# A change to a kernel

A Trainium2 kernel in raw Bass. Each change is traced through the code before it is run; then its result is given, and at the end why.

## The inputs

From the reference program:

~~~python
D_MODEL = 1024
BATCH = 1
SEQ = 128
DEPTH = 1
DEC_BATCH = 1
DEC_SEQ = 512
PAST_LEN = 128
GRID_W = 64
H_ATT = 8
HEAD_DIM = 64
D_ATT = H_ATT * HEAD_DIM
D_HYENA = 512
D_MIX = D_ATT + D_HYENA
D_IN = 3 * D_ATT + 3 * D_HYENA
NA_ROWS = 8
NA_COLS = 16
Q_BLOCK = 128
SHORT_CONV = 3
FILTER_BANDS = 16
EMB_DIM = 1 + 2 * FILTER_BANDS
FILTER_FF = 64
DECAY_TARGET = 1e-2
FAST_DECAY_PCT = 0.3
SLOW_DECAY_PCT = 1.5
MIN_DECAY = math.log(DECAY_TARGET) / SLOW_DECAY_PCT
MAX_DECAY = math.log(DECAY_TARGET) / FAST_DECAY_PCT
N_GROUPS = 4
EXPERTS_PER_GROUP = 4
N_EXPERTS = N_GROUPS * EXPERTS_PER_GROUP
TOP_K = 2
D_EXPERT = 512
N_MOD = 6
EPS = 1e-6
NEG_INF = -1e30
kernel_name = "hybrid_na_hyena_hmoe_diffusion_step"
f32 = jnp.float32
~~~

The reference program's inputs, by name, type and shape:

~~~text
x_prompt: float32 [1, 128, 1024]
x_sample: float32 [1, 512, 1024]
cache_k: float32 [1, 1, 128, 8, 64]
cache_v: float32 [1, 1, 128, 8, 64]
c: float32 [1, 1024]
c_ctx: float32 [1024]
w_ada: float32 [1, 1024, 6144]
b_ada: float32 [1, 6144]
norm1_g: float32 [1, 1024]
w_in: float32 [1, 1024, 3072]
rpb: float32 [1, 8, 15, 31]
conv_w: float32 [1, 3, 1536]
conv_b: float32 [1, 1536]
filt_w1: float32 [1, 33, 64]
filt_b1: float32 [1, 64]
filt_w2: float32 [1, 64, 64]
filt_b2: float32 [1, 64]
filt_w3: float32 [1, 64, 1024]
filt_freq: float32 [1, 64]
hyena_skip: float32 [1, 512]
gnorm_att: float32 [1, 512]
gnorm_hyena: float32 [1, 512]
w_out: float32 [1, 1024, 1024]
norm2_g: float32 [1, 1024]
router_grp_w: float32 [1, 1024, 4]
router_grp_b: float32 [1, 4]
router_exp_w: float32 [1, 1024, 16]
router_exp_b: float32 [1, 16]
w_gate: float32 [1, 16, 1024, 512]
w_up: float32 [1, 16, 1024, 512]
w_down: float32 [1, 16, 512, 1024]
final_g: float32 [1024]
~~~

## The kernel

This version passes the check below. Parts that the changes do not touch are left out, as marked.

~~~python
import math
from contextlib import ExitStack
import numpy as np
import concourse.bass as bass
from concourse import mybir
F32 = mybir.dt.float32
F16 = mybir.dt.float16
F32R = mybir.dt.float32r
I32 = mybir.dt.int32
U32 = mybir.dt.uint32
ALU = mybir.AluOpType
ACT = mybir.ActivationFunctionType
AX = mybir.AxisListType.X
P = 128
D = 1024
KT = D // P
LAT, CTX = 512, 128
TOK = LAT + CTX
NT = TOK // P
CT = NT - 1
H, DH = 8, 64
CH = 512
CB = CH // P
GRID_W, NA_ROWS, NA_COLS = 64, 8, 16
ROWS = LAT // GRID_W
# ... lines 26 to 28 left out
FE = 512
# ... lines 30 to 32 left out
PI_A = float(np.float32(6.28125))
PI_B = float(np.float32(np.float32(1.9353071795e-3) * 1.0))
PI_B = float(np.floor(PI_B * 2 ** 22) / 2 ** 22)
PI_C = float(np.float32(TWO_PI - PI_A - PI_B))
CAP = 128
QW = 1024
HALVES = 2
WQ, WK, WV, WX0, WX1, WVH = range(6)
HY = [WVH, WX1, WX0]
NA_FIRST = 4
# ... lines 43 to 48 stand in the diff
    def add(name, eng, bank=None):
        if bank is None:
            bank = turn[0] % 6
            turn[0] += 1
        jobs.append((name, bank, eng))
    for layer in range(2):
        for i in range(2):
            add((f"mlp{layer + 1}", i), "dve")
        if layer == 0:
            add(("ckT",), "act")
# ... lines 59 to 85 left out
    add(("invp",), "dve")
    for c in "qk":
        for cb in range(CB):
            add((c, cb), "act")
        add((c + "p",), "act")
        if c == "q":
            add(("hst",), "dve")
# ... lines 93 to 108 stand in the diff
        for n in range(2):
            if b < NT:
                add(("wa", b, n), "dve")
                add(("wh", b, n), "dve")
            if n == 0 and b > 1:
                for g in range(2):
                    add(("h2T", b - 2, g), "act")
# ... lines 116 to 119 left out
JOBS = psum_jobs()
JOB = {name: i for i, (name, _, _) in enumerate(JOBS)}
ORD = {}
for _name, _bank, _eng in JOBS:
    ORD[_name] = 1 + sum(1 for n in ORD if JOBS[JOB[n]][2] == _eng)
# ... lines 125 to 130 left out
PROJ = [(w, next(i for i, c in enumerate(CHUNKS) if c == ("win", w))) for w in HY + [WQ, WK, WV]]
WIN_KB = [[167, 171, 140, 178], [182, 186, 190, 194], [167, 171, 140, 178],
          [147, 151, 155, 159], [163, 167, 188, 192], [171, 178, 182, 163]]
HYROW = range(3)
def last_jobs():
    seen, out = 0, []
    for c in CHUNKS:
        if c[0] == "dft":
            out.append(("kf", CT - 1, 1) if seen == 0 else ("uf", CT - 1, 1))
# ... lines 140 to 148 left out
        else:
            out.append({WQ: ("qp",), WK: ("kp",), WV: ("V", NT - 1)}[c[1]])
# ... lines 151 to 153 left out
for _i, _c in enumerate(CHUNKS):
    FIRST_USE.setdefault(_c, []).append(_i)
def program(nc, a, outs):
    ctx = ExitStack()
    with ctx:
        def sb(name, shape, dt=F32):
            return ctx.enter_context(nc.sbuf_tensor(name, shape, dt))
        def sem(name):
            return ctx.enter_context(nc.semaphore(name))
        bank = [ctx.enter_context(nc.psum_tensor(f"bank{i}", [P, 512], F32)) for i in range(8)]
# ... lines 164 to 172 left out
        hT = part("hT", 84, [P, KT, TOK], F32)
        hTh, hTl = part("hTh", 64, [P, KT, TOK]), part("hTl", 84, [P, KT, TOK])
        WP = [[part(f"WP{c}{r}", kb, [P, QW]) for r, kb in enumerate(kbs)] for c, kbs in enumerate(WIN_KB)]
        WH = part("WH", 128, [P, HALVES, 4, QW])
        slot_kb = [0, 16, 32, 48, 164, 180]
        slot = [part(f"slot{i}", kb, [P, 4 * QW], F32)[:, :] for i, kb in enumerate(slot_kb)]
        WL = [part(f"WL{i}", kb, [P, 4, QW]) for i, kb in enumerate(slot_kb)]
        big = sb("big", [P, 198 * KB])
        def at(kb, *shape):
            n = int(np.prod(shape))
            v = big[:, int(kb * KB):int(kb * KB) + n]
            if len(shape) == 1:
                return v
            names = "abcd"[:len(shape)]
            return v.rearrange(f"p ({' '.join(names)}) -> p {' '.join(names)}",
                               **{x: s for x, s in zip(names[1:], shape[1:])})
# ... lines 189 to 191 left out
        zf = at(134, TOK)
        mw3 = at(136.5, 2 * CH)
        mh = [at(140.5, TOK), at(143, TOK)]
        KR, KI = at(147, NT, CH), at(157, NT, CH)
        mtmp = [at(167, TOK), at(169.5, TOK)]
        fbuf = at(172, 2, CH)
        xn = at(178, NT, D)
        UW = 644
# ... lines 200 to 204 left out
        YR, YI = at(188, NT, CH), at(167, NT, CH)
        ytmp = at(140, 2, CH)
        hyoT = at(104, CB, TOK)
        sq = at(178, CB, TOK)
        t1 = at(140, 2, TOK)
        QT, KTt = at(114.25, CB, TOK), at(124.5, CB, TOK)
        V = at(134.75, NT, CH)
# ... lines 212 to 220 stand in the diff
        attT = at(186, CB, TOK)
        gt1 = at(84, 2, D)
        G2 = at(92, 2, D)
        SH2 = [at(180, D), at(100, D)]
        wtmp = at(122.25, 2, 2, 512)
        h2 = at(130.5, 2, D)
        h2T = at(138.5, 2, KT, P)
# ... lines 228 to 239 left out
        ckT = sb("ckT", [P, CB, P])
        craw = at(176, CH)
        cv = at(196, CH)
# ... lines 243 to 253 left out
        maskb = sb("maskb", [P, 3, 3 * NA_COLS])
# ... lines 255 to 262 left out
        rmx = sb("rmx", [P, 4])
        nmx = sb("nmx", [P, 4])
        rsum = sb("rsum", [P, 4])
        rinv = sb("rinv", [P, 4])
# ... lines 267 to 277 left out
        h2_dram = nc.dram_tensor("h2_scratch", [TOK, D], F32).ap()
# ... lines 279 to 303 left out
        mx_ok, p_ok = sem("mx_ok"), sem("p_ok")
        att_rt = sem("att_root")
        pv_ok = sem("pv_ok")
# ... lines 307 to 328 left out
        g2row_in, pn_ok = sem("g2row_in"), sem("probs_normed")
# ... lines 330 to 334 left out
        def full(eng, *name):
            eng.wait_ge(pe_full, JOB[name] + 1)
            return bank[JOBS[JOB[name]][1]]
        def have(eng, *name):
            eng.wait_ge(drained[JOBS[JOB[name]][2]], ORD[name])
        def drain(ins, *name):
            return ins.then_inc(drained[JOBS[JOB[name]][2]], 1)
# ... lines 342 to 348 left out
        def win_low(dve, c, r):
            i = PROJ[c][1]
            dve.wait_ge(wp_high, 4 * c + r + 1)
            dve.tensor_tensor(WL[i % NRING][:, r, :], slot[i % NRING][:, r * QW:(r + 1) * QW],
                              WP[c][r][:, :].bitcast(F32), ALU.subtract).then_inc(wp_low, 1)
# ... lines 354 to 365 left out
        def wait_pv(eng, u):
            if u % H == H - 1:
                full(eng, "o", u // H)
            else:
                eng.wait_ge(pv_ok, u // H * (H - 1) + u % H + 1)
        def turned_h2(act, b):
            for g in range(2):
                bk = full(act, "h2T", b, g)
                if b >= 2:
                    full(act, "rt", b - 2)
                drain(act.copy(h2T[:, b % 2, 4 * g:4 * g + 4, :].rearrange("p a b -> p (a b)"), bk[:, :]), "h2T", b, g)
# ... lines 377 to 442 left out
        def _(pool):
# ... lines 444 to 449 left out
            link(pool.affine_select(out=ident[:, :], in_=ident[:, :], compare_op=ALU.not_equal, fill=1.0,
                                    base=0, pattern=[[-1, P]], channel_multiplier=1))
            link(pool.memset(ones[:, :], 1.0))
            link(pool.affine_select(out=tri[:, :], in_=ones[:, :], compare_op=ALU.is_gt, fill=0.0,
                                    base=0, pattern=[[1, P]], channel_multiplier=-1))
# ... lines 455 to 459 left out
            pool.dma_start(maskb[:, :, :], a["maskb"]).then_inc(in_small, 16)
            have(pool, "invp")
            have(pool, "hst")
            for r in range(ROWS):
                pool.dma_start(base[r * NA_COLS:(r + 1) * NA_COLS].rearrange("p h r c -> p h (r c)"),
                               a["rpb"][:, :, (NA_ROWS - 1 - r) * 3 * NA_COLS:(2 * NA_ROWS - 1 - r) * 3 * NA_COLS])\
                    .then_inc(in_base, 16)
            link(pool.memset(Tm, 0.0))
            pool.wait_ge(in_small, 5 * 16)
            pool.wait_ge(in_base, 16 * ROWS)
            def load_modulations():
                for q in m_out:
                    pool.wait_ge(q, 8 * (N_ADA - NA_FIRST))
                have(pool, "V", NT - 1)
                full(pool, "hst")
                for c in range(2):
                    for dst, v, s_in in ((gt1[:, c, :], 2, gt1_in), (G2[:, c, :], 4, g2_in), (SH2[c], 3, sh2_in)):
                        pool.dma_start(dst, m_dram[c:c + 1, v * D:(v + 1) * D].rearrange("a n -> (a n)")
                                       .partition_broadcast(P)).then_inc(s_in, 16)
            for u in range(CT * H):
                b, h = u // H, u % H
                if u >= 3:
                    have(pool, "s", u - 3)
                kts = key_tiles(b)
                kind = 0 if b == 0 else 2 if b == CT - 1 else 1
# ... lines 485 to 494 stand in the diff
            def store_h2(b):
                pool.wait_ge(h2_ok, b + 1)
                pool.dma_start(h2_dram[b * P:(b + 1) * P, :], h2[:, b % 2, :]).then_inc(h2_out[b % 2], 16)
            pool.wait_ge(gt1_in, 32)
            pool.wait_ge(in_x, 32)
            for b in range(NT):
                for n in range(2):
                    i = 2 * b + n
                    have(pool, "wh", b, n)
                    w = wtmp[:, i % 2, 0, :]
                    link(pool.tensor_tensor(w, w, gt1[:, b // CT, n * 512:(n + 1) * 512], ALU.mult))
# ... lines 506 to 539 left out
            def results(table):
                for t in range(NT):
                    for k, buf in enumerate((ya, yb)):
# ... lines 543 to 550 left out
            for t in range(NT):
                pool.wait_ge(f_b, t + 1)
                pool.tensor_tensor(yb[:, t, :], yb[:, t, :], gt2[:, t // CT, :], ALU.mult).then_inc(f_c, 1)
        @block.scalar
        def _(act):
# ... lines 556 to 572 left out
            for layer in range(2):
                act.wait_ge(sin_arg, layer + 1)
                act.activation(mh[layer][0:FF, :], mtmp[0][0:FF, :], ACT.Sin).then_inc(sin_ok, 1)
                if layer == 0:
                    b = full(act, "ckT")
                    drain(act.copy(ckT[:, :, :].rearrange("p a b -> p (a b)"), b[:, :]), "ckT")
# ... lines 579 to 585 left out
            act.activation(ss[:, 1, :], ss[:, 0, :], ACT.Sqrt, bias=epsb[:, :]).then_inc(x_rt, 1)
            for kt in range(NT):
                for ri, K in enumerate((KR, KI)):
                    b = full(act, "kf", kt, ri)
                    drain(act.copy(K[:, kt, :], b[:, :]), "kf", kt, ri)
                if kt == 0:
                    act.wait_ge(x_rs, 1)
                act.activation(xn[:, kt, :], x[:, kt, :], ACT.Copy, scale=ss[:, 2, kt:kt + 1]).then_inc(xn_ok, 1)
# ... lines 594 to 596 left out
            for k in range(KT):
                have(act, "xT", k)
                act.copy(hTh[:, k, 0:LAT], hT[:, k, 0:LAT]).then_inc(hTh_ok, 1)
            full(act, "xTp", 1)
            win_high(act, 0, 3)
            have(act, "xTp", 1)
            act.copy(hTh[:, :, LAT:TOK], hT[:, :, LAT:TOK]).then_inc(hTh_ok, 1)
            for c in range(3):
                for cb in range(CB):
# ... lines 606 to 610 left out
                    dst = ustrip[:, cb, 1:1 + LAT].rearrange("p (r b c) -> p b r c", r=ROWS, c=NA_COLS)
                    drain(act.copy(dst, b[:, :].rearrange("p (b r c) -> p b r c", r=ROWS, c=NA_COLS)), "hy", c, cb)
# ... lines 613 to 617 left out
                drain(act.copy(ustrip[:, :, LAT + 2:LAT + 2 + CTX],
                               b[:, :].rearrange("p (a n) -> p a n", n=CTX)), "hyp", c)
                have(act, "hyp", c)
                for cb in range(CB):
                    dst = (z[:, cb], ctmp[:, cb % 2], x0[:, cb])[c][:, 0:UW - 3]
                    if c == 1 and cb >= 2:
                        act.wait_ge(z_ok, cb - 1)
                    act.activation(dst, ustrip[:, cb, 1:UW - 2], ACT.Identity, scale=cwb[:, HYROW[c], cb, 1:2],
                                   bias=cwb[:, HYROW[c], cb, 3:4]).then_inc(tap_ok, 1)
            for t in range(NT):
                b = full(act, "zT", t)
                drain(act.copy(zt[:, t, :], b[:, :]), "zT", t)
# ... lines 630 to 633 left out
            for j in range(NA_FIRST, N_ADA):
                have(act, "ada", j)
# ... lines 636 to 646 left out
                act.wait_ge(hyo_ok, CB)
                act.activation(sq[:, cb, :], hyoT[:, cb, :], ACT.Square).then_inc(hsq_ok, 1)
            full(act, "invp")
            for r in range(4):
                win_high(act, 4, r)
            act.wait_ge(hsq_ok, CB)
            for cb in range(CB):
# ... lines 654 to 660 stand in the diff
                    if ch == "k" and cb < 3:
                        full(act, "hst")
                        win_high(act, 5, cb)
                b = full(act, ch + "p")
                if ch == "k":
                    win_high(act, 5, 3)
                drain(act.activation(dst[:, :, LAT:TOK], b[:, :].rearrange("p (a n) -> p a n", n=CTX), ACT.Copy,
                                     scale=scale), ch + "p")
            for t in range(NT):
                b = full(act, "V", t)
                drain(act.copy(V[:, t, :], b[:, :]), "V", t)
            b = full(act, "nk")
            drain(act.copy(nkb, b[:, :]), "nk")
            have(act, "nk")
            act.dma_start(outs["v"], V[:, CT, :]).then_inc(kv_out, 16)
            act.dma_start(outs["k"], nkb).then_inc(kv_out, 16)
# ... lines 677 to 686 stand in the diff
                b = full(act, "pt", u)
                if u >= 2:
                    wait_pv(act, u - 2)
                drain(act.copy(PT[:, u % 2, 0:nk, :].rearrange("p a b -> p (a b)"), b[:, 0:nk * P]), "pt", u)
# ... lines 691 to 703 stand in the diff
            have(act, "ast", NT - 1)
            act.activation(ss[:, 4, :], ss[:, 3, :], ACT.Sqrt, scale=1.0 / CH, bias=epsb[:, :]).then_inc(att_rt, 1)
            for b in range(NT + 2):
                if b > 1:
                    turned_h2(act, b - 2)
                if b < NT:
                    act.wait_ge(wt2_ok, 2 * b + 2)
                    link(act.activation(sqd, x[:, b, :], ACT.Square, scale=1.0 / 32.0, accum_out=ss[:, 0, b:b + 1]))
                    act.activation(ss[:, 1, b:b + 1], ss[:, 0, b:b + 1], ACT.Sqrt, bias=epsb[:, :]).then_inc(n_rt, 1)
            act.wait_ge(route_e, 1)
            act.activation(R[:, 1, :, 0:NG], R[:, 0, :, 0:NG], ACT.Exp).then_inc(route_a, 1)
            act.wait_ge(route_e, 2)
            act.activation(R[:, 9, :, 0:1], R[:, 8, :, 0:1], ACT.Exp).then_inc(route_a, 1)
# ... lines 717 to 722 left out
            def rows_high(n):
                for g in range(2):
                    act.wait_ge(xgT_full, n * 2 + (g + 1))
                    act.copy(xgTh[:, 4 * g:4 * g + 4, :].rearrange("p a b -> p (a b)"), bank[g][:, :]).then_inc(xh_ok, 1)
            def step(p, i, s, m=None):
# ... lines 728 to 734 left out
                if m != NE:
                    act.wait_ge(used[0], n * 4 + 4)
                    wait_past(act, hid_ok, n)
                    act.activation(sil, bank[2][:, :], ACT.Silu).then_inc(sil_ok, 1)
                if m != 0:
                    act.wait_ge(hidT_full, n)
                    act.copy(hidTh[:, :, :].rearrange("p a b -> p (a b)"), bank[4][:, :]).then_inc(hh_ok, 1)
# ... lines 742 to 748 left out
                if m != 0:
                    act.wait_ge(used[2], n * 4)
                    wait_past(act, y_out[1 - s], (n - 1 - (1 - s)) * 8)
                    act.copy(yout[:, 1 - s, 0:512], bank[5][:, :]).then_inc(y_cpA, 1)
# ... lines 753 to 772 left out
            for t in range(NT + 1):
                if t < NT:
                    act.wait_ge(yab_in[t], 32)
                    act.activation(ya[:, t, :], ya[:, t, :], ACT.Copy, scale=wts[:, 0, t:t + 1]).then_inc(f_a, 1)
                if t > 0:
# ... lines 778 to 780 left out
                    act.activation(ss[:, 1, q:q + 1], ss[:, 0, q:q + 1], ACT.Sqrt, bias=epsb[:, :]).then_inc(f_rt, 1)
        @block.vector
        def _(dve):
# ... lines 784 to 790 left out
            def ada(j):
# ... lines 792 to 799 left out
                drain(dve.tensor_tensor(m, b[0:2, :], b_buf[r][:, j % 2, :], ALU.add), "ada", j)
# ... lines 801 to 805 left out
            for layer in range(2):
# ... lines 807 to 809 left out
                for i, (lo, hi) in enumerate(((0, LAT), (LAT, TOK))):
                    b = full(dve, f"mlp{layer + 1}", i)
                    drain(dve.tensor_scalar(v[:, lo:hi], b[0:FF, 0:hi - lo], mlp_c[:, layer:layer + 1], mlp_c[:, 2:3],
# ... lines 813 to 821 left out
            for t in range(NT):
                b = full(dve, "filt", t, 0)
                drain(dve.tensor_tensor(fbuf[:, 0, :], b[:, :], dec[:, t, :], ALU.mult), "filt", t, 0)
                b = full(dve, "filt", t, 1)
                drain(dve.scalar_tensor_tensor(out=fbuf[:, 1, :], in0=b[:, :], scalar=bmask[:, t:t + 1],
# ... lines 827 to 829 left out
                dve.tensor_tensor(d_flt[:, t, :], fbuf[:, 0, :], fbuf[:, 1, :], ALU.subtract).then_inc(filt_ok, 1)
# ... lines 831 to 837 left out
            drain(dve.scalar_tensor_tensor(out=mcol[:, 0], in0=mc[:, 1], scalar=1.0,
# ... lines 839 to 846 left out
            def input_low(k):
                dve.wait_ge(hTh_ok, k + 1)
                part = (slice(None), k, slice(0, LAT)) if k < KT else (slice(None), slice(None), slice(LAT, TOK))
                dve.tensor_tensor(hTl[part], hT[part], hTh[part].bitcast(F32), ALU.subtract).then_inc(hTl_ok, 1)
            for k in range(KT):
                b = full(dve, "xT", k)
                drain(dve.tensor_scalar(hT[:, k, 0:LAT], b[:, :], mcol[:, 0, k, 0:1], mcol[:, 1, k, 0:1],
# ... lines 854 to 856 left out
            for g in range(2):
# ... lines 858 to 862 left out
                drain(ins, "xTp", g)
# ... lines 864 to 869 left out
            for c in range(3):
# ... lines 871 to 873 left out
                for cb in range(CB):
                    n += 1
                    dst = (z[:, cb], ctmp[:, cb % 2], x0[:, cb])[c][:, 0:UW - 3]
                    w = cwb[:, HYROW[c], cb, :]
                    dve.wait_ge(tap_ok, n)
                    link(dve.scalar_tensor_tensor(out=dst, in0=ustrip[:, cb, 0:UW - 3], scalar=w[:, 0:1], in1=dst,
                                                  op0=ALU.mult, op1=ALU.add))
                    dve.scalar_tensor_tensor(out=dst, in0=ustrip[:, cb, 2:UW - 1], scalar=w[:, 2:3], in1=dst,
                                             op0=ALU.mult, op1=ALU.add).then_inc(conv_ok, 1)
                    dve.wait_ge(conv_ok, n)
                    if c == 1:
                        dve.tensor_tensor(z[:, cb, 0:UW - 3], z[:, cb, 0:UW - 3], dst, ALU.mult).then_inc(z_ok, 1)
            for kt in range(NT):
                re, im = full(dve, "uf", kt, 0), None
                yr, yi = YR[:, kt, :], YI[:, kt, :]
                if kt == 0:
                    have(dve, "kf", NT - 1, 1)
                link(dve.tensor_tensor(yr, re[:, :], KR[:, kt, :], ALU.mult))
                drain(dve.tensor_tensor(yi, re[:, :], KI[:, kt, :], ALU.mult), "uf", kt, 0)
                im = full(dve, "uf", kt, 1)
                link(dve.tensor_tensor(ytmp[:, 0, :], im[:, :], KI[:, kt, :], ALU.mult))
                drain(dve.tensor_tensor(ytmp[:, 1, :], im[:, :], KR[:, kt, :], ALU.mult), "uf", kt, 1)
                have(dve, "uf", kt, 1)
                link(dve.tensor_tensor(yr, yr, ytmp[:, 0, :], ALU.subtract))
# ... lines 898 to 906 left out
            for cb in range(CB):
                b = full(dve, "inv", cb)
                drain(dve.scalar_tensor_tensor(out=t1[:, cb % 2, 0:LAT], in0=z[:, cb, 0:LAT], scalar=chn[:, 0, cb:cb + 1],
                                               in1=b[:, :], op0=ALU.mult, op1=ALU.add), "inv", cb)
                have(dve, "inv", cb)
                nat = "p (r b c) -> p r b c"
                link(dve.tensor_tensor(hyoT[:, cb, 0:LAT].rearrange(perm, r=ROWS, c=NA_COLS),
                                       t1[:, cb % 2, 0:LAT].rearrange(nat, r=ROWS, c=NA_COLS),
                                       x0[:, cb, 0:LAT].rearrange(nat, r=ROWS, c=NA_COLS), ALU.mult))
            b = full(dve, "invp")
            for cb in range(CB):
                ins = dve.scalar_tensor_tensor(out=t1[:, cb % 2, cb // 2 * P:cb // 2 * P + P], in0=z[:, cb, LAT + 1:LAT + 1 + CTX],
                                               scalar=chn[:, 0, cb:cb + 1], in1=b[:, cb * P:(cb + 1) * P],
                                               op0=ALU.mult, op1=ALU.add)
            drain(ins, "invp")
            have(dve, "invp")
            for cb in range(CB):
                dve.tensor_tensor(hyoT[:, cb, LAT:TOK], t1[:, cb % 2, cb // 2 * P:cb // 2 * P + P],
                                  x0[:, cb, LAT + 1:LAT + 1 + CTX], ALU.mult).then_inc(hyo_ok, 1)
# ... lines 926 to 929 left out
                win_low(dve, 4, r)
            b = full(dve, "hst")
            drain(dve.tensor_copy(ss[:, 5, :], b[:, 0:NT]), "hst")
            have(dve, "hst")
            dve.tensor_copy(rsh[:, 1, :], ss[:, 5, :]).then_inc(hrt, 1)
            for r in range(4):
                win_low(dve, 5, r)
# ... lines 937 to 959 stand in the diff
                    dve.wait_ge(osq_ok, b - 1)
                r = oraw[:, b % 2]
                drain(dve.tensor_copy(r.rearrange("p a n -> p (a n)"), bk[:, :]), "o", b)
                if b == 0:
                    dve.wait_ge(kv_out, 32)
                have(dve, "o", b)
                dve.tensor_tensor(attT[:, :, b * P:(b + 1) * P], r, chn[:, 2, :].unsqueeze(2).broadcast_to([P, CB, P]),
                                  ALU.mult).then_inc(att_ok, 1)
            def out_sums(b):
                dve.wait_ge(osq_ok, b + 1)
                if b >= 2:
                    full(dve, "ast", b - 2)
                link(dve.tensor_tensor(osq[:, 0:2, :], osq[:, 0:2, :], osq[:, 2:4, :], ALU.add))
                dve.tensor_tensor(osum[:, b % 2, :], osq[:, 0, :], osq[:, 1, :], ALU.add).then_inc(osum_ok, 1)
# ... lines 974 to 990 stand in the diff
            link(dve.reciprocal(rsh[:, 1, :], ss[:, 6, :]))
            dve.wait_ge(att_rt, 2)
            link(dve.reciprocal(rsh[:, 0, :], ss[:, 4, :]))
            def modulated(b):
                c = b // CT
                dve.wait_ge(n_rt, b + 1)
                link(dve.reciprocal(ss[:, 2, b:b + 1], ss[:, 1, b:b + 1]))
# ... lines 998 to 1003 left out
            def logits(b):
                bk = full(dve, "rt", b)
                drain(dve.tensor_tensor(lg[:, b, :], bk[:, 0:NG + NE], rb[:, :], ALU.add), "rt", b)
# ... lines 1007 to 1009 left out
            for b in range(NT):
                for n in range(2):
                    i = 2 * b + n
                    w = wtmp[:, i % 2, 0, :]
                    bk = full(dve, "wa", b, n)
                    if i >= 2:
                        dve.wait_ge(wt2_ok, i - 1)
                    drain(dve.tensor_scalar(w, bk[:, :], rsh[:, 0, b:b + 1], None, ALU.mult), "wa", b, n)
                    have(dve, "wa", b, n)
                    bk = full(dve, "wh", b, n)
                    drain(dve.scalar_tensor_tensor(out=w, in0=bk[:, :], scalar=rsh[:, 1, b:b + 1], in1=w,
# ... lines 1021 to 1028 left out
            have(dve, "rt", NT - 1)
# ... lines 1030 to 1035 left out
            def first_max(val, mx, out, tmp, low):
                link(dve.tensor_reduce(mx, val, AX, ALU.max))
                link(dve.tensor_tensor(out, val, over4(mx), ALU.is_equal))
                link(dve.scalar_tensor_tensor(out=tmp, in0=out, scalar=-float(NG),
                                              in1=iota[:, 0:NG].unsqueeze(1).broadcast_to([P, NT, NG]),
# ... lines 1041 to 1045 left out
            dve.tensor_tensor(r4(0), gl, over4(r1(2)), ALU.subtract).then_inc(route_e, 1)
# ... lines 1047 to 1053 left out
            dve.tensor_tensor(r1(8), r1(12), r1(2), ALU.subtract).then_inc(route_e, 1)
# ... lines 1055 to 1060 left out
            bk = full(dve, "rank")
            rk = R[:, 10]
            drain(dve.tensor_copy(rk, bk[:, 0:NT * NE].rearrange("p (t e) -> p t e", e=NE)), "rank")
# ... lines 1064 to 1070 left out
            def numbers(n, s):
                dve.wait_ge(idx_full, n + 1)
                wait_past(dve, xg_in[s], (n - s) * 8)
                dve.tensor_copy(idx[:, s:s + 1], bank[7][:, 0:1]).then_inc(idx_ok, 1)
# ... lines 1075 to 1081 left out
            def low_parts(w, n, s):
                for r in range(4):
                    dve.wait_ge(high_ok[w], n * 4 + (r + 1))
                    dve.tensor_tensor(WL[3 * s + w][:, r, :], quarter(s, w, r),
                                      WH[:, high_half(w, s), r, :].bitcast(F32), ALU.subtract).then_inc(low_ok[w], 1)
            def step(p, i, s, m=None):
# ... lines 1088 to 1099 left out
                if m != NE:
# ... lines 1101 to 1103 left out
                    dve.tensor_tensor(hid, sil, bank[3][:, :], ALU.mult).then_inc(hid_ok, 1)
# ... lines 1105 to 1109 left out
                if m != 0:
                    dve.wait_ge(used[2], n * 4)
                    wait_past(dve, y_out[1 - s], (n - 1 - (1 - s)) * 8)
                    dve.tensor_copy(yout[:, 1 - s, 512:1024], bank[6][:, :]).then_inc(y_cpD, 1)
            def rest_of_routing():
# ... lines 1115 to 1132 left out
                bk = full(dve, "total")
                drain(dve.tensor_reduce(R[:, 12, 0, 0:1], bk[:, 0:NE], AX, ALU.max), "total")
# ... lines 1135 to 1170 left out
        def _(pe):
            def open_bank(*name):
                j = JOB[name]
                prev = [q for q in range(j) if JOBS[q][1] == JOBS[j][1]]
                if prev:
                    have(pe, *JOBS[prev[-1]][0])
                return bank[JOBS[j][1]]
            def close(ins):
                ins.then_inc(pe_full, 1)
            def group(out, terms, start=True):
                for i, (l, r) in enumerate(terms):
                    ins = pe.matmul(out, l, r, start=(i == 0), stop=(i == len(terms) - 1))
                return ins
# ... lines 1184 to 1187 left out
            def turn(out, src):
                return pe.transpose(out, src, ident[:, :])
# ... lines 1190 to 1268 left out
            def win_parts(c, k, lo, hi):
                cols = slice(k % 2 * 512 + lo, k % 2 * 512 + hi)
# ... lines 1271 to 1273 left out
            def project(job, jobp, c):
                for cb in range(CB):
                    b = open_bank(*job, cb)
                    close(split_group(b[:, :], [(win_parts(c, k, cb * P, (cb + 1) * P), input_parts(k, 0, LAT))
                                                for k in range(KT)], c if cb == 0 else None))
                b = open_bank(*jobp)
                pe.wait_ge(hTl_ok, KT + 1)
                for cb in range(CB):
                    ins = split_group(b[:, cb * P:(cb + 1) * P],
                                      [(win_parts(c, k, cb * P, (cb + 1) * P), input_parts(k, LAT, TOK))
                                       for k in range(KT)])
                close(ins)
# ... lines 1286 to 1288 left out
            for t in range(NT):
                b = open_bank("zT", t)
                lo = t * P if t < CT else LAT + 1
                for cb in range(CB):
                    ins = turn(b[:, cb * P:(cb + 1) * P], z[:, cb, lo:lo + P])
                close(ins)
            have(pe, "zT", NT - 1)
            F = chunk(("dft",), 1).rearrange("p (a t k) -> p a t k", a=2, k=LAT)
            for kt in range(NT):
                for ri in range(2):
                    b = open_bank("uf", kt, ri)
                    if kt < CT:
                        close(group(b[:, :], [(F[:, ri, t, kt * P:(kt + 1) * P], zt[:, t, :]) for t in range(CT)]))
                    else:
                        close(pe.matmul(b[:, :], dftp[:, ri, :], zt[:, CT, :], start=True, stop=True))
# ... lines 1304 to 1306 left out
            F = chunk(("idft",)).rearrange("p (a t k) -> p a t k", a=2, k=LAT)
            for cb in range(CB):
                b = open_bank("inv", cb)
                close(group(b[:, :], [(Y[:, kt, cb * P:(cb + 1) * P], F[:, ri, kt, :])
                                      for ri, Y in enumerate((YR, YI)) for kt in range(CT)]))
            b = open_bank("invp")
            for cb in range(CB):
                ins = group(b[:, cb * P:(cb + 1) * P], [(Y[:, CT, cb * P:(cb + 1) * P], dftp[:, 2 + ri, :])
                                                        for ri, Y in enumerate((YR, YI))])
            close(ins)
            project(("q",), ("qp",), 3)
            b = open_bank("hst")
# ... lines 1319 to 1321 left out
            close(ins)
            project(("k",), ("kp",), 4)
            for t in range(NT):
                b = open_bank("V", t)
                close(split_group(b[:, :], [(input_parts(k, t * P, (t + 1) * P), win_parts(5, k, 0, 512))
                                            for k in range(KT)], 5 if t == 0 else None))
            have(pe, "kp")
            b = open_bank("nk")
            for cb in range(CB):
                ins = turn(b[:, cb * P:(cb + 1) * P], KTt[:, cb, LAT:TOK])
# ... lines 1332 to 1382 stand in the diff
            pe.wait_ge(att_ok, NT)
            def route(b):
                pe.wait_ge(h2_ok, b + 1)
                for g in range(2):
                    bk = open_bank("h2T", b, g)
                    for j in range(4):
                        ins = turn(bk[:, j * P:(j + 1) * P], h2[:, b % 2, (4 * g + j) * P:(4 * g + j + 1) * P])
                    close(ins)
                have(pe, "h2T", b, 1)
                bk = open_bank("rt", b)
                close(group(bk[:, 0:NG + NE], [(h2T[:, b % 2, k, :], rw[:, k, :]) for k in range(KT)]))
            pe.wait_ge(in_small, 80)
            for b in range(NT):
                for n in range(2):
                    for job, src, k0 in (("wa", attT, 0), ("wh", hyoT, CB)):
                        bk = open_bank(job, b, n)
                        close(group(bk[:, :], [(src[:, cb, b * P:(b + 1) * P], Ws[n][:, k0 + cb, :])
# ... lines 1400 to 1406 left out
            bk = open_bank("rank")
            pe.matmul(bk[:, 0:NT * NE], tri[:, :], A, start=True, stop=False)
            for q in range(NT - 1):
                ins = pe.matmul(bk[:, (q + 1) * NE:NT * NE], ones[:, :],
                                A[:, q, :].unsqueeze(1).broadcast_to([P, NT - 1 - q, NE]), start=False, stop=q == NT - 2)
            close(ins)
            bk = open_bank("total")
            close(group(bk[:, 0:NE], [(ones[:, :], A[:, t, :]) for t in range(NT)]))
            have(pe, "rank")
            def numbers(n, s):
                pe.wait_ge(sel_ok, n + 1)
                wait_past(pe, idx_ok, n)
                group(bank[7][:, 0:1], [(sel[:, s, t, :], tid[:, t:t + 1]) for t in range(NT)]).then_inc(idx_full, 1)
            def turn_rows(n, s):
                pe.wait_ge(xg_in[s], (n - s) * 8 + 16)
                wait_past(pe, xl_ok, n * 2)
                for g in range(2):
                    for j in range(4):
                        ins = turn(bank[g][:, j * P:(j + 1) * P], xg[:, s, (4 * g + j) * P:(4 * g + j + 1) * P])
                    ins.then_inc(xgT_full, 1)
            def step(p, i, s, m=None):
# ... lines 1428 to 1430 left out
                for w, freed in ((0, sil_ok), (1, hid_ok)):
# ... lines 1432 to 1434 left out
                    for r in range(4):
                        pe.wait_ge(low_ok[w], n * 4 + (r + 1))
                        for k in range(2):
                            cols = slice(k * FE, (k + 1) * FE)
                            ins = products(bank[2 + w][:, :], (xgTh[:, 2 * r + k, :], xgTl[:, 2 * r + k, :]),
# ... lines 1440 to 1450 left out
                if m != 0:
# ... lines 1452 to 1454 left out
                    for f in range(FE // P):
                        pe.wait_ge(low_ok[2], (n - 1) * 4 + (f + 1))
                        for half in range(2):
                            cols = slice(half * 512, (half + 1) * 512)
                            ins = products(bank[5 + half][:, :], (hidTh[:, f, :], hidTl[:, f, :]),
                                           (WH[:, high_half(2, 1 - s), f, cols], WL[3 * (1 - s) + 2][:, f, cols]),
                                           f == 0, f == 3)
                        ins.then_inc(used[2], 1)
            def turn_hidden(n):
                pe.wait_ge(hid_ok, n)
                wait_past(pe, hl_ok, n - 1)
                for f in range(FE // P):
                    ins = turn(bank[4][:, f * P:(f + 1) * P], hid[:, f * P:(f + 1) * P])
                ins.then_inc(hidT_full, 1)
            def one_pass(p):
# ... lines 1470 to 1472 left out
                have(pe, "total")
# ... lines 1474 to 1480 left out
def constants():
    f = np.float32
    feats, decs = [], []
    lo, hi = math.log(1e-2) / 1.5, math.log(1e-2) / 0.3
    deltas = np.abs(np.linspace(lo, hi, CH))
    fb = np.linspace(1e-4, 15, 16)[:, None]
    for L in (LAT, CTX):
        t = np.linspace(0.0, 1.0, L)[None, :]
        w = 2.0 * np.pi * np.arange(L)[None, :] / L
        feats.append(np.concatenate([t, np.cos(fb * w), -np.sin(fb * w)], axis=0))
        decs.append(np.exp(-t.T * deltas[None, :]))
    bmask = np.ones((P, NT))
    bmask[0, 0] = bmask[0, CT] = 0.0
    def transforms(L):
        n, k = np.arange(L)[:, None], np.arange(L)[None, :]
        th = np.pi * ((2 * k + 1) * n % (4 * L)) / (2 * L) * 1.0
        th = 2 * np.pi * ((2 * k + 1) * n % (4 * L)) / (4 * L)
        return np.cos(th), -np.sin(th)
    def tiles(m):
        return m.reshape(-1, P, m.shape[1]).transpose(1, 0, 2)
    c, s = transforms(LAT)
    dft = np.stack([np.stack([tiles(c), tiles(s)], 1).reshape(P, -1),
# ... lines 1503 to 1509 stand in the diff
            cs = min(max(qc - NA_COLS // 2, 0), GRID_W - NA_COLS)
            kc = (b - 1) * NA_COLS + np.arange(3 * NA_COLS)
            maskb[p, kind, (kc >= cs) & (kc < cs + NA_COLS)] = 0.0
    return {
        "zf": np.concatenate(feats, 1).astype(f), "dec": np.concatenate(decs, 0).astype(f),
        "bmask": bmask.astype(f), "dft": dft.astype(f), "dftp": dftp.astype(f), "maskb": maskb.astype(f),
        "iota": np.tile(np.arange(P, dtype=np.float16), (P, 1)),
        "tid": (np.arange(NT)[None, :] * P + np.arange(P)[:, None]).astype(np.float16),
    }
def kernel(**inp):
    import concourse.bacc as bacc
    from concourse.bass_utils import run_bass_kernel_spmd
    g = {k: np.asarray(v) for k, v in inp.items()}
    def cols(v):
        return v.reshape(-1, P).T
    latent = g["x_sample"][0].reshape(ROWS, CT, NA_COLS, D).transpose(1, 0, 2, 3).reshape(LAT, D)
    taps = np.stack([*g["conv_w"][0], g["conv_b"][0]], 0)
    padded = np.pad(g["rpb"][0], ((0, 0), (0, 0), (NA_COLS, NA_COLS)))
    shifted = np.stack([padded[:, :, NA_COLS - 1 - c:4 * NA_COLS - 1 - c] for c in range(NA_COLS)], 0)
    arrays = {
        "x": np.concatenate([latent, g["x_prompt"][0]], 0),
        "cond": np.stack([cols(g["c"][0]), cols(g["c_ctx"])], 2),
        "ck": g["cache_k"][0, 0].reshape(CTX, CH), "cv": g["cache_v"][0, 0].reshape(CTX, CH),
        "w_ada": g["w_ada"][0], "b2": np.broadcast_to(g["b_ada"], (2, 6 * D)), "w_in": g["w_in"][0],
        "w_out": g["w_out"][0], "w_gate": g["w_gate"][0], "w_up": g["w_up"][0], "w_down": g["w_down"][0],
        "g1c": cols(g["norm1_g"][0]), "g2r": np.broadcast_to(g["norm2_g"], (2, D)), "fg": g["final_g"],
        "cwb": np.stack([taps[:, (c - WX0) * CH:(c - WX0 + 1) * CH].reshape(4, CB, P).transpose(2, 1, 0) for c in HY], 1),
        "chn": np.stack([cols(g["hyena_skip"][0]), cols(g["gnorm_hyena"][0]), cols(g["gnorm_att"][0])], 1),
        "w1": g["filt_w1"][0], "w2": g["filt_w2"][0], "w3": g["filt_w3"][0],
        "mlp_c": np.stack([g["filt_b1"][0], g["filt_b2"][0], g["filt_freq"][0]], 1),
        "rw": np.concatenate([g["router_grp_w"][0], g["router_exp_w"][0]], 1),
        "rb": np.concatenate([g["router_grp_b"][0], g["router_exp_b"][0]], 0),
        "rpb": shifted.reshape(NA_COLS, H, -1),
# ... lines 1543 to 1546 left out
    for name, v in arrays.items():
        v = np.ascontiguousarray(v)
        sent["in_" + name] = v
        a[name] = nc.dram_tensor("in_" + name, v.shape, mybir.dt.from_np(v.dtype), kind="ExternalInput").ap()
    shapes = {"y": (TOK, D), "k": (CTX, CH), "v": (CTX, CH)}
    outs = {n: nc.dram_tensor("out_" + n, s, F32, kind="ExternalOutput").ap() for n, s in shapes.items()}
# ... lines 1553 to 1555 left out
    ys = y[:LAT].reshape(CT, ROWS, NA_COLS, D).transpose(1, 0, 2, 3).reshape(1, LAT, D)
    kv = (1, 1, CTX, H, DH)
    return y[LAT:].reshape(1, CTX, D), ys, r["out_k"].reshape(kv), r["out_v"].reshape(kv)
~~~

## The check

Each version is built for the chip and then run in the instruction-level simulator with its race detector on. The run must end, and the outputs must be finite and agree with the reference within bounds. A version can fail by a data race, a semaphore race, a deadlock, NaN or inf, wrong values, a read of memory that it has not written, or a refusal by the build. The simulator fills memory that was never written with NaN and refuses most reads of bytes that still belong to an earlier tile. The race detector takes semaphore waits and drains, with what follows from them, as order. Queue order serves between TensorE's matmuls and transposes, except in the row-tile case below; on another engine it does not order a compute instruction's write after an earlier compute instruction's read, whatever the distance. It also counts as data races, when nothing orders them, two engines on one PSUM bank and 32-partition quadrant, reads included; two matmuls from different row tiles of one tiling mode into one bank and quadrant; and two Pool instructions in which different Q7 cores both read or both write the same 16 partitions, the cores being counted from each operand's start partition. A wait on an engine's compute instruction covers its earlier compute instructions. Most reads of SBUF or PSUM bytes last written under another tensor's name are refused, padding included.

## Change 1, to the kernel above

~~~diff
--- before.py
+++ after.py
@@ -43,6 +43,9 @@
 N_ADA = 12
 def key_tiles(b):
     return [t for t in (b - 1, b, b + 1) if 0 <= t < CT] if b < CT else []
+PAIRS = H // 2
+def heads(v):
+    return 2 * v, 2 * v + 1
 def psum_jobs():
     jobs = []
     turn = [0]
@@ -93,16 +96,17 @@
     for t in range(NT):
         add(("V", t), "act")
     add(("nk",), "act")
-    units = [(b, h) for b in range(NT) for h in range(H)]
-    for u in range(-2, len(units) + 1):
-        if u + 2 < len(units):
-            add(("s", u + 2), "dve", (u + 2) % 3)
-        if 0 <= u < len(units):
-            add(("pt", u), "act", 3 + u % 3)
-        if u >= 1 and (u - 1) % H == H - 1:
-            add(("o", (u - 1) // H), "dve", 6)
-        if u - 1 >= H and (u - 1) % H == 3:
-            add(("ast", (u - 1) // H - 1), "dve", 7)
+    for v in range(-1, PAIRS * NT + 1):
+        if v + 1 < PAIRS * NT:
+            for u in heads(v + 1):
+                add(("s", u), "dve", u % 4)
+        if v >= 1 and v % PAIRS == 0:
+            add(("o", v // PAIRS - 1), "dve", 6)
+        if v > PAIRS and v % PAIRS == 2:
+            add(("ast", v // PAIRS - 1), "dve", 7)
+        if 0 <= v < PAIRS * NT:
+            for u in heads(v):
+                add(("pt", u), "act", 4 + u % 2)
     add(("ast", NT - 1), "dve", 7)
     turn[0] = 0
     for b in range(NT + 2):
@@ -212,9 +216,9 @@
         nkb = at(188, CH)
         base = at(145, H, NA_ROWS, 3 * NA_COLS)
         Tm = at(157, 3, 512)
-        pr = at(164, 2, 512)
-        PT = at(168, 2, 4, P)
-        sc = at(172, 2, 512)
+        pr = at(0, 4, 512)
+        PT = at(8, 2, 4, P)
+        sc = at(48, 4, 512)
         oraw = at(176, 2, CB, P)
         osq = at(184, CB, P)
         osum = at(163, 2, P)
@@ -485,10 +489,10 @@
                 for j, t in enumerate(kts):
                     dt = t - b + 1
                     out = Tm[:, u % 3, P * (1 + j):P * (2 + j)].rearrange("p (r c) -> p r c", c=NA_COLS)
-                    in0 = base[:, h, :, dt * NA_COLS:(dt + 1) * NA_COLS]
-                    in1 = maskb[:, kind, dt * NA_COLS:(dt + 1) * NA_COLS].unsqueeze(1)\
+                    in1 = base[:, h, :, dt * NA_COLS:(dt + 1) * NA_COLS]
+                    in0 = maskb[:, kind, dt * NA_COLS:(dt + 1) * NA_COLS].unsqueeze(1)\
                         .broadcast_to([P, NA_ROWS, NA_COLS])
-                    last = pool.tensor_tensor(out, in0, in1, ALU.add)
+                    last = pool.tensor_tensor(out, in0, in1, ALU.subtract)
                 last.then_inc(tm_ok, 1)
                 if u == 3:
                     load_modulations()
@@ -654,7 +658,7 @@
                 act.activation(hyoT[:, cb, :], hyoT[:, cb, :], ACT.Copy, scale=chn[:, 1, cb:cb + 1]).then_inc(hg_ok, 1)
             have(act, "invp")
             act.dma_start(cv, a["cv"]).then_inc(in_ctx, 16)
-            for ch, dst, scale in (("q", QT, DH ** -0.5), ("k", KTt, 1.0)):
+            for ch, dst, scale in (("q", QT, -DH ** -0.5), ("k", KTt, 1.0)):
                 for cb in range(CB):
                     b = full(act, ch, cb)
                     drain(act.activation(dst[:, cb, 0:LAT], b[:, :], ACT.Copy, scale=scale), ch, cb)
@@ -677,10 +681,10 @@
             def exps(u):
                 b, h = u // H, u % H
                 n = P * (1 + len(key_tiles(b)))
-                act.wait_ge(mx_ok, u + 1)
-                if u >= 2:
-                    full(act, "pt", u - 2)
-                act.activation(pr[:, u % 2, 0:n], sc[:, u % 2, 0:n], ACT.Exp, bias=nmx[:, u % 4:u % 4 + 1],
+                have(act, "s", u)
+                if u >= 4:
+                    full(act, "pt", u - 4)
+                act.activation(pr[:, u % 4, 0:n], sc[:, u % 4, 0:n], ACT.Exp, bias=nmx[:, u % 4:u % 4 + 1], scale=-1.0,
                                accum_out=rsum[:, u % 4:u % 4 + 1]).then_inc(p_ok, 1)
             def probs_turned(u):
                 nk = 1 + len(key_tiles(u // H))
@@ -691,13 +695,15 @@
             def att_squares(b):
                 have(act, "o", b)
                 act.activation(osq, oraw[:, b % 2], ACT.Square).then_inc(osq_ok, 1)
-            exps(0)
-            for u in range(NT * H):
-                if u + 1 < NT * H:
-                    exps(u + 1)
-                probs_turned(u)
-                if u % H == 1 and u > H:
-                    att_squares(u // H - 1)
+            for v in range(-1, PAIRS * NT):
+                if v + 1 < PAIRS * NT:
+                    for u in heads(v + 1):
+                        exps(u)
+                if v >= 0:
+                    for u in heads(v):
+                        probs_turned(u)
+                if v > PAIRS and v % PAIRS == 0:
+                    att_squares(v // PAIRS - 1)
             act.wait_ge(hrt, 1)
             act.activation(ss[:, 6, :], ss[:, 5, :], ACT.Sqrt, scale=1.0 / CH, bias=epsb[:, :]).then_inc(att_rt, 1)
             att_squares(NT - 1)
@@ -937,23 +943,20 @@
             def scores(u):
                 b = full(dve, "s", u)
                 n = P * (1 + len(key_tiles(u // H)))
-                if u >= 2:
-                    dve.wait_ge(p_ok, u - 1)
+                if u >= 4:
+                    dve.wait_ge(p_ok, u - 3)
                 if u < CT * H:
                     dve.wait_ge(tm_ok, u + 1)
                 else:
                     dve.wait_ge(tm_ok, CT * H)
-                drain(dve.tensor_tensor_reduce(sc[:, u % 2, 0:n], b[:, 0:n], Tm[:, u % 3, 0:n], 1.0, -3.0e38,
-                                               ALU.add, ALU.max, rmx[:, u % 4:u % 4 + 1]), "s", u)
-                have(dve, "s", u)
-                dve.tensor_scalar(nmx[:, u % 4:u % 4 + 1], rmx[:, u % 4:u % 4 + 1], -1.0, None, ALU.mult)\
-                   .then_inc(mx_ok, 1)
+                drain(dve.tensor_tensor_reduce(sc[:, u % 4, 0:n], b[:, 0:n], Tm[:, u % 3, 0:n], 1.0, 3.0e38,
+                                               ALU.add, ALU.min, nmx[:, u % 4:u % 4 + 1]), "s", u)
             def normed(u):
                 n = P * (1 + len(key_tiles(u // H)))
                 c = slice(u % 4, u % 4 + 1)
                 dve.wait_ge(p_ok, u + 1)
                 link(dve.reciprocal(rinv[:, c], rsum[:, c]))
-                dve.tensor_scalar(pr[:, u % 2, 0:n], pr[:, u % 2, 0:n], rinv[:, c], None, ALU.mult).then_inc(pn_ok, 1)
+                dve.tensor_scalar(pr[:, u % 4, 0:n], pr[:, u % 4, 0:n], rinv[:, c], None, ALU.mult).then_inc(pn_ok, 1)
             def out_tile(b):
                 bk = full(dve, "o", b)
                 if b >= 2:
@@ -974,17 +977,19 @@
             def stat(b):
                 bk = full(dve, "ast", b)
                 drain(dve.tensor_copy(ss[:, 3, b:b + 1], bk[:, b:b + 1]), "ast", b)
-            for u in range(-2, NT * H + 1):
-                if u + 2 < NT * H:
-                    scores(u + 2)
-                if u >= -1 and u + 1 < NT * H:
-                    normed(u + 1)
-                if u >= 1 and (u - 1) % H == H - 1:
-                    out_tile((u - 1) // H)
-                if u - 1 >= H and (u - 1) % H == 2:
-                    out_sums((u - 1) // H - 1)
-                if u - 1 >= H and (u - 1) % H == 3:
-                    stat((u - 1) // H - 1)
+            for v in range(-1, PAIRS * NT + 1):
+                if v + 1 < PAIRS * NT:
+                    for u in heads(v + 1):
+                        scores(u)
+                if v >= 1 and v % PAIRS == 0:
+                    out_tile(v // PAIRS - 1)
+                if v > PAIRS and v % PAIRS == 2:
+                    stat(v // PAIRS - 1)
+                if v + 1 < PAIRS * NT:
+                    for u in heads(v + 1):
+                        normed(u)
+                if v > PAIRS and v % PAIRS == 1:
+                    out_sums(v // PAIRS - 1)
             out_sums(NT - 1)
             stat(NT - 1)
             dve.wait_ge(att_rt, 1)
@@ -1332,51 +1337,61 @@
             close(ins)
             have(pe, "V", NT - 1)
             pe.wait_ge(in_ctx, 32)
-            def scores(u):
-                b, h = u // H, u % H
-                hp, pair = h % 2 * DH, h // 2
-                bk = open_bank("s", u)
-                q = QT[hp:hp + DH, pair, b * P:(b + 1) * P]
-                kc = ckT[hp:hp + DH, pair, :] if b < CT else KTt[hp:hp + DH, pair, LAT:TOK]
-                ins = pe.matmul(bk[:, 0:P], q, kc, start=True, stop=True)
+            def scores(v):
+                b, pair = v // PAIRS, v % PAIRS
                 kts = key_tiles(b)
+                for u in heads(v):
+                    hp = u % 2 * DH
+                    bk = open_bank("s", u)
+                    kc = ckT[hp:hp + DH, pair, :] if b < CT else KTt[hp:hp + DH, pair, LAT:TOK]
+                    ins = pe.matmul(bk[:, 0:P], QT[hp:hp + DH, pair, b * P:(b + 1) * P], kc, start=True, stop=True)
+                    if not kts:
+                        close(ins)
                 if kts:
-                    ins = pe.matmul(bk[:, P:P * (1 + len(kts))], q,
-                                    KTt[hp:hp + DH, pair, kts[0] * P:(kts[-1] + 1) * P], start=True, stop=True)
-                close(ins)
+                    for u in heads(v):
+                        hp = u % 2 * DH
+                        bk = bank[JOBS[JOB[("s", u)]][1]]
+                        close(pe.matmul(bk[:, P:P * (1 + len(kts))], QT[hp:hp + DH, pair, b * P:(b + 1) * P],
+                                        KTt[hp:hp + DH, pair, kts[0] * P:(kts[-1] + 1) * P], start=True, stop=True))
             def turn_probs(u):
                 bk = open_bank("pt", u)
                 pe.wait_ge(pn_ok, u + 1)
                 for j in range(1 + len(key_tiles(u // H))):
-                    ins = turn(bk[:, j * P:(j + 1) * P], pr[:, u % 2, j * P:(j + 1) * P])
+                    ins = turn(bk[:, j * P:(j + 1) * P], pr[:, u % 4, j * P:(j + 1) * P])
                 close(ins)
-            def values(u):
-                b, h = u // H, u % H
-                cols = slice(h * DH, (h + 1) * DH)
-                hp, pair = h % 2 * DH, h // 2
-                if h == 0:
+            def values(v):
+                b, pair = v // PAIRS, v % PAIRS
+                if pair == 0:
                     open_bank("o", b)
-                have(pe, "pt", u)
-                vs = [cv[:, cols]] if b < CT else [V[:, CT, cols]]
-                vs += [V[:, t, cols] for t in key_tiles(b)]
-                ins = group(bank[6][hp:hp + DH, pair * P:(pair + 1) * P], [(v, PT[:, u % 2, j, :]) for j, v in enumerate(vs)])
-                if h == H - 1:
-                    close(ins)
-                else:
-                    ins.then_inc(pv_ok, 1)
+                have(pe, "pt", 2 * v + 1)
+                kts = key_tiles(b)
+                for j in range(1 + len(kts)):
+                    for u in heads(v):
+                        h = u % H
+                        cols = slice(h * DH, (h + 1) * DH)
+                        hp = h % 2 * DH
+                        w = V[:, kts[j - 1], cols] if j else cv[:, cols] if b < CT else V[:, CT, cols]
+                        ins = pe.matmul(bank[6][hp:hp + DH, pair * P:(pair + 1) * P], w, PT[:, u % 2, j, :],
+                                        start=j == 0, stop=j == len(kts))
+                        if j == len(kts):
+                            if h == H - 1:
+                                close(ins)
+                            else:
+                                ins.then_inc(pv_ok, 1)
             def att_stat(b):
                 bk = open_bank("ast", b)
                 pe.wait_ge(osum_ok, b + 1)
                 close(pe.matmul(bk[:, b:b + 1], osum[:, b % 2, :], ones[:, 0:1], start=True, stop=True))
-            for u in range(-2, NT * H + 1):
-                if u + 2 < NT * H:
-                    scores(u + 2)
-                if 0 <= u < NT * H:
-                    turn_probs(u)
-                if u >= 1:
-                    values(u - 1)
-                if u - 1 >= H and (u - 1) % H == 3:
-                    att_stat((u - 1) // H - 1)
+            for v in range(-1, PAIRS * NT + 1):
+                if v + 1 < PAIRS * NT:
+                    scores(v + 1)
+                if v >= 1:
+                    values(v - 1)
+                if v > PAIRS and v % PAIRS == 2:
+                    att_stat(v // PAIRS - 1)
+                if 0 <= v < PAIRS * NT:
+                    for u in heads(v):
+                        turn_probs(u)
             att_stat(NT - 1)
             Ws = [chunk(("wout", n)).rearrange("p (k n) -> p k n", n=512) for n in range(2)]
             pe.wait_ge(hg_ok, CB)
@@ -1503,7 +1518,7 @@
                     np.stack([tiles(c.T / LAT), tiles(s.T / LAT)], 1).reshape(P, -1)])
     c, s = transforms(CTX)
     dftp = np.stack([c, s, c.T / CTX, s.T / CTX], 1)
-    maskb = np.full((P, 3, 3 * NA_COLS), -1e30)
+    maskb = np.full((P, 3, 3 * NA_COLS), 1e30)
     for kind, b in enumerate((0, 1, LAT // P - 1)):
         for p in range(P):
             qc = b * NA_COLS + p % NA_COLS
~~~

### Trace

1. The hunks in the diff's order.
- `PAIRS = 4` and `heads(v)` are new.
- `psum_jobs`: the attention order goes by pairs. "s" takes banks 0..3, "pt" takes banks 4..5, "o" bank 6 and "ast" bank 7.
- Scratch: `pr` is at 0 KB with 4 slots, `PT` at 8 KB, `sc` at 48 KB with 4 slots.
- Pool: `Tm` becomes mask minus base.
- ACT: the `QT` scale turns negative. `exps` waits on "s", uses 4 slots and `scale=-1.0`. The loop goes by `v`, with a new condition for `att_squares`.
- DVE: `scores` takes a minimum straight into `nmx`, and `mx_ok` is gone. `normed` uses 4 slots and the loop is new.
- PE: `scores(v)` and `values(v)` interleave two heads, and the loop is new.
- `maskb` is filled with +1e30.

2. Does the job list match the PE closes? For each `v` PE runs `scores(v + 1)`, `values(v - 1)`, `att_stat`, then `turn_probs`. The list adds s, o, ast, pt. At v=-1 it has s0, s1. At v=4 it has s10, s11, "o" 0, pt8, pt9; PE closes "o" 0 in `values(3)` on h=7. At v=6 "ast" 0 stands before pt12 and pt13 on both sides. At v=20 "o" 4 comes, and then "ast" 4. `pe_full` values agree. The DVE drains run s, o, ast in each trip, which matches `ORD`.

3. Row tiles. The head pair reads partitions 0..63 and 64..127, so it uses two row tiles. Do they meet in one bank? `u % 4` gives the two heads different banks. A bank always keeps the same parity of head, and `open_bank` waits for the drain of u-4. The second matmul of a head (columns from P) has `start=True` and clears bits only; the first one's group is already complete, so its data stay. No conflict arises.

4. `values`: two groups are interleaved in bank 6, at output partitions 0..63 and 64..127. The Trainium skill's PSUM page states that the zero region is the bank times the quadrants written, so one head's `start` does not clear the other's bits. Earlier pairs use other columns and are finished. `pv_ok` gets 7 increments per block, in head order, which is what `wait_pv` counts. `have(pe, "pt", 2 * v + 1)` covers both heads, because ACT drains them in order.

5. Signs. `QT` is negated, so the bank holds -s. `Tm` is 1e30 or 0 minus base, and zero in the first 128 columns. `sc` = -(s+base) or about 1e30, and its minimum is -(max). `Exp(-sc + nmx)` gives exp(s+base-max), and masked entries go to 0. The initial 3.0e38 suits a minimum. The values are right.

6. Four-slot reuse. `scores(u)` writes `sc[u%4]` and `nmx[u%4]` after `dve.wait_ge(p_ok, u - 3)`, which is the completion of exp u-4. `exps(u)` writes `pr` and `rsum` after `full(act, "pt", u - 4)`. That needs `pn_ok` u-3, so the reciprocal of u-4 has read `rsum`. `rinv` is rewritten after `p_ok` u+1, which follows from the same chain. `PT[u%2]` waits on `wait_pv(u - 2)`. Pool rewrites `Tm` slots after `have(pool, "s", u - 3)`. With `mx_ok` removed, `have(act, "s", u)` covers `nmx`, because the same instruction produces it. All of these are ordered.

7. Space. `pr` takes 4*512*4 = 8 KB (0..8), `PT` 4 KB (8..12), and `sc` 8 KB (48..56). They lie over slot 0 (0..16) and slot 3 (48..64). Which chunks occupy those slots during attention, and what loads them next, depends on `CHUNKS` and on load code that is left out. PE reaches the first attention scores after `have(pe, "V", NT - 1)`, so the projections have been read. The wout slots cannot be placed from the printed lines. This stays open.

8. The squares. Who feeds `out_sums(0)`? DVE's condition is `if v > PAIRS and v % PAIRS == 1: out_sums(v // PAIRS - 1)`. The first hit is v=5, b=0, and it runs `dve.wait_ge(osq_ok, 1)`. `osq_ok` is raised in `att_squares`, once per call. ACT calls it under `if v > PAIRS and v % PAIRS == 0`, in `range(-1, 20)`. At v=4 the test `4 > 4` is false. At v=8 it calls `att_squares(1)`, at v=12 `att_squares(2)`, at v=16 `att_squares(3)`, and after the loop `att_squares(4)`. Block 0 is never squared. The removed lines had `u % H == 1 and u > H`, which at u=9 gave block 0. So there are four calls where five are needed.

9. Can the first call, at ACT v=8, still release DVE v=5?
- DVE v=4: `scores(10)`, `scores(11)`, `out_tile(0)`, normed 10 and 11.
- DVE v=5: `scores(12)`, `scores(13)`, normed 12 and 13, then the wait for `osq_ok` >= 1, with the count at 0.
- ACT v=5: `exps(12)` and `exps(13)` pass, then `probs_turned(10)` and `probs_turned(11)`.
- ACT v=6: `exps(14)` runs `have(act, "s", 14)`. The drain of s14 belongs to DVE v=6, behind the stalled wait. ACT stops before v=8.
- PE v=6: `att_stat(0)` waits for `osum_ok` >= 1, which only `out_sums(0)` raises. PE stops too.

DVE waits on ACT and ACT waits on DVE, so the cycle is closed on every schedule.

10. Do earlier trips stall by themselves? At v=0 PE closes s2 and s3, and DVE drains them. `exps(2)` and `exps(3)` precede `probs_turned(0)`, and `normed(2)` waits for `p_ok` 3, which comes. `exps(4)` needs pt0, turned by PE at v=0. At DVE v=4 `out_tile(0)` needs `values(3)`, which PE reaches at v=4. Nothing stops before v=5.

11. Weighing. The missing `att_squares(0)` is certain and is met in the sixth pair of attention. A clash of the scratch with a chunk load would be a race met earlier, but no printed line shows one. Arithmetic, banks and slot reuse close. The forecast is a deadlock between DVE's wait on `osq_ok` and ACT's wait on score 14.

Verdict before the run: it deadlocks (chance of passing: 3 in 100).

### Result

The version deadlocked.

~~~text
DeadlockException: Deadlock detected!
simulate(): machine quiescent with 23 timeline(s) still parked — deadlock:
  core 0 I-106: parked on SemWait { wait: SyncWait { sync_type: semaphore, id: 104, ant_name: Some("pe_bank_full"), wait_mode: sem_ge_imm, wait_value: Some(219), wait_reg: None }, receive_overhead_ns: 0 }
  core 0 I-2919: parked on SemWait { wait: SyncWait { sync_type: semaphore, id: 206, ant_name: Some("osq_ok"), wait_mode: sem_ge_imm, wait_value: Some(1), wait_reg: None }, receive_overhead_ns: 7 }
  core 0 I-319: parked on SemWait { wait: SyncWait { sync_type: semaphore, id: 106, ant_name: Some("dve_bank_drained"), wait_mode: sem_ge_imm, wait_value: Some(69), wait_reg: None }, receive_overhead_ns: 35 }
[cut]
~~~

## Trying a fix

Steps 8 and 9: I-2919 parked on `osq_ok` at wait_value 1 is `out_sums(0)`; I-319's `dve_bank_drained` 69 is likely score 14. The list is cut. ACT's condition must include v=4, so five squares match five sums. The other `v > PAIRS` tests use nonzero remainders.

~~~diff
--- before.py
+++ after.py
@@ -703,5 +703,5 @@
                     for u in heads(v):
                         probs_turned(u)
-                if v > PAIRS and v % PAIRS == 0:
+                if v >= PAIRS and v % PAIRS == 0:
                     att_squares(v // PAIRS - 1)
             act.wait_ge(hrt, 1)
~~~

At ACT v=4 the call waits for "o" 0, which DVE drains in its own v=4, before `out_sums(0)`. Later squares overwrite `osq` only after a later `out_tile`, which follows the previous sums on DVE. Counts then close at five. The remaining risk is the scratch at 0 and 48 KB against chunk loads that are left out, which the deadlock may have hidden; a pass is likely. Chance of passing: 86 in 100.

The patched version passed the check.

The run confirms that the deadlock is gone and the outputs agree; the patched version was not run on a chip. The patch cures the fault: it adds only the missing call, with its own wait and increment, and keeps the whole regrouping. The reading of I-319 as score 14 rests on left-out jobs, and the pass does not prove that reading.

## Why change 1 failed

The deciding rule comes from the code: each wait needs its increment, reachable without passing that wait. Before the change, `u % H == 1 and u > H` called `att_squares` for block 0 at u=9; the remainder 1 let the strict test admit the first block. A chip would hang too: the Trainium skill's page on debugging hangs lists unsatisfiable semaphore waits as a cause.

The trace in hindsight. Step 8 decided it by listing the `v` values at which ACT and DVE act; step 9 showed that the call at v=8 cannot be reached.

One slip, in step 11: "met in the sixth pair of attention". At v=5 DVE handles `heads(6)`, units 12 and 13, the seventh pair. The cause is unaffected.

Step 7 left the scratch at 0, 8 and 48 KB open, because the chunk loads are left out. The patched version keeps those places and passed, so the simulator finds no clash there; nothing more is settled for the chip.

To carry over. When a software-pipelined loop is regrouped into coarser trips, list for each engine the trip and block of every guarded call. A guard such as `v > PAIRS` with `v % PAIRS == 0` skips the first block that a consumer one trip later waits for.
